# A change to a kernel

A Trainium2 kernel in Tile. Each change is traced through the code before it is run; then its result is given, and at the end why.

## The inputs

From the reference program:

~~~python
D_MODEL = 1024
BATCH = 1
SEQ = 256
DEPTH = 1
GRID_W = 64
CTX_LEN = 256
ATTN_WIDTH = 512
N_HEADS = 8
N_KV_HEADS = 2
HEAD_DIM = ATTN_WIDTH // N_HEADS
KV_REP = N_HEADS // N_KV_HEADS
KV_WIDTH = N_KV_HEADS * HEAD_DIM
CONV_WIDTH = D_MODEL - ATTN_WIDTH
CONV_HEADS = 8
CONV_K = 3
MIX_WIDTH = ATTN_WIDTH + CONV_WIDTH
IN_COLS = ATTN_WIDTH + 2 * KV_WIDTH + 3 * CONV_WIDTH
ROPE_THETA = 10000.0
ROPE_AXIS_DIM = HEAD_DIM // 2
ROPE_FREQS = ROPE_AXIS_DIM // 2
Q_BLOCK = 128
N_GROUPS = 4
EXPERTS_PER_GROUP = 8
N_EXPERTS = N_GROUPS * EXPERTS_PER_GROUP
TOP_K = 2
D_EXPERT = 768
MOE_BLOCK = 128
N_MOD = 6
EPS = 1e-6
CHUNK = 64
D_FF = 2816
FFN_RES_WEIGHT = 0.5
ADA_SUBLAYERS = 3
ADA_WIDTH = ADA_SUBLAYERS * 3 * D_MODEL
MLA_HEADS = 8
MLA_Q_RANK = 256
MLA_KV_RANK = 128
MLA_NOPE = 64
MLA_ROPE = 32
MLA_V = 64
CA_HEADS = 8
CA_HEAD_DIM = 64
CA_LEFT_CHUNKS = 8
CA_BAND = CA_LEFT_CHUNKS + 1
MAX_REL_DIST = 256
CA_WIDTH = CA_HEADS * CA_HEAD_DIM
NEG_INF = -1e30
def setup_inputs(seed=0):
    out = dict(first_inputs(seed))
    for name, value in second_inputs(seed + 1).items():
        if name != "x":
            out[name + "_2"] = value
    return out
def setup_inputs(seed=0):
    import zlib
    import numpy as np
    out = dict(_drawn_inputs(seed))
    spreads = {}
    factors = {'norm1_g': 4.949,
     'q_norm_g': 8.0,
     'k_norm_g': 8.0,
     'attn_out_g': 6.32,
     'conv_out_g': 8.0,
     'norm2_g': 4.715,
     'final_g': 2.836,
     'mla_q_norm_2': 8.0,
     'mla_kv_norm_2': 2.829,
     'rel_bias_2': 4.384,
     'ffn2_norm_2': 3.848}
    for name, (base, spread) in spreads.items():
        noise = np.random.default_rng([zlib.crc32(name.encode()), seed]).standard_normal(out[name].shape)
        drawn = base * np.exp(spread * noise) if base else spread * noise
        out[name] = __import__('jax').numpy.asarray(drawn.astype(out[name].dtype))
    for name, factor in factors.items():
        out[name] = (out[name] * factor).astype(out[name].dtype)
    return out
~~~

## The kernel

This version passes the check below. Parts that the changes do not touch are left out, as marked.

~~~python
import math
from contextlib import ExitStack
import numpy as np
import concourse.bass as bass
import concourse.tile as tile
from concourse import mybir
from concourse.bass import ds
from concourse._compat import with_exitstack
F32 = mybir.dt.float32
F32R = mybir.dt.float32r
I32 = mybir.dt.int32
AF = mybir.ActivationFunctionType
OP = mybir.AluOpType
AX = mybir.AxisListType
PSUM = bass.MemoryType.PSUM
DRAM = bass.MemoryType.DRAM
P = 128
D = 1024
KD = D // P
T = 256
# ... lines 21 to 59 left out
    I = inputs
# ... lines 61 to 89 left out
def tile_kernel(ctx: ExitStack, tc: tile.TileContext, A: dict, out: bass.AP):
    nc = tc.nc
    SB = dict(reuse_waits="tile")
    psum = {}
    def cut(**tags):
# ... lines 95 to 99 left out
        psum["pool"] = psum["stack"].enter_context(
            tc.tile_pool(name="psum_" + "_".join(tags), bufs=1, space=PSUM, **SB))
# ... lines 102 to 106 left out
    def mm_bank(name="mm"):
# ... lines 108 to 111 left out
    def split(hi, lo, src, eng=None):
        nc.scalar.copy(hi, src)
        (eng or nc.vector).tensor_tensor(lo, src, hi.bitcast(F32), op=OP.subtract)
# ... lines 115 to 118 left out
    keep = ctx.enter_context(tc.tile_pool(name="keep", bufs=1))
    small = ctx.enter_context(tc.tile_pool(name="small", bufs=2))
# ... lines 121 to 134 left out
    ones = keep.tile([P, P], F32, name="ones")
    nc.gpsimd.memset(ones, 1.0)
# ... lines 137 to 139 left out
    X = keep.tile([P, 2, D], F32, name="X")
# ... lines 141 to 146 left out
    def wide(shape, tag, name=None):
        return wides["pool"].tile(shape, F32, tag=tag, bufs=dict(tmp=2, dg=4, full=2, sq=4)[tag], name=name or tag)
    def load_part(pool, W, part):
        raws = []
        for q in range(2):
# ... lines 152 to 154 left out
            raws.append(raw)
        return raws
# ... lines 157 to 160 left out
    def gemv_steps(raws, sT, bias=None, R=None):
        ps = mm_bank("gv")
        if R is None:
            R = wide([P, 512], "tmp", "R")
        if bias is not None:
            r, row = bias
            for j in range(4):
                nc.tensor.matmul(ps[32 * j:32 * j + 32, :256], ones[r:r + 1, 0:32], row[:, 256 * j:256 * j + 256],
                                 start=True, stop=False, tile_position=(r, 32 * j))
        for k in range(KD):
            for j in range(4):
                nc.tensor.matmul(ps[32 * j:32 * j + 32, :256], sT[:, k, :],
                                 raws[k // 4][:, k % 4, 256 * j:256 * j + 256],
                                 start=(bias is None and k == 0), stop=(k == KD - 1), tile_position=(0, 32 * j))
# ... lines 175 to 177 left out
    def all_sums(acc):
        ps = mm_bank("gv")
        R = wide([P, 512], "tmp", "R")
        for j in range(4):
            nc.tensor.matmul(ps[32 * j:32 * j + 32, :256], ones[:, 0:32], acc[:, 256 * j:256 * j + 256],
                             start=True, stop=True, tile_position=(0, 32 * j))
# ... lines 184 to 192 left out
    def gemv_mod(R, dst, b, g=None, col=0):
        nc.vector.tensor_tensor(jh(dst), gemv_cols(R)[:, :, col:col + 97:32], jh(b), op=OP.add)
        if g is not None:
            nc.vector.scalar_tensor_tensor(dst, dst, 1.0, g, op0=OP.add, op1=OP.mult)
    def gemv_modp(R, dst, b, g=None):
        R, m = R[:, 0:256], R[:, 256:512]
        qk = lambda a: a.rearrange("p (q k) -> p q k", k=KD)
        nc.vector.tensor_tensor(qk(m), qk(R), ka("dsel")[:, :, None].to_broadcast([P, 32, KD]), op=OP.mult)
        nc.vector.tensor_reduce(dst, m.rearrange("p (q k) -> p k q", k=KD), axis=AX.X, op=OP.add)
        nc.vector.tensor_tensor(dst, dst, b, op=OP.add)
        if g is not None:
# ... lines 204 to 207 left out
    def row_sums_steps(raws, s, acc, brow=None):
        nc.scalar.activation(acc, raws[0][:, 0], AF.Copy, scale=s[:, 0:1])
        if brow is not None:
            r, row = brow
            nc.vector.tensor_tensor(acc[r:r + 1], acc[r:r + 1], row, op=OP.add)
        for k in range(1, KD):
            nc.vector.scalar_tensor_tensor(acc, raws[k // 4][:, k % 4], s[:, k:k + 1], acc, op0=OP.mult, op1=OP.add)
# ... lines 215 to 220 left out
    def sum_bcast_steps(acc):
        for n in range(2):
            ns = slice(512 * n, 512 * n + 512)
            ps = mm_bank("bc")
            nc.tensor.matmul(ps, ones, acc[:, ns], start=True, stop=True)
            nc.scalar.copy(acc[:, ns], ps)
            yield n
    def keep_warm(n, src, bank=acc_bank):
        ps = bank("warm")
        for i in range(n):
            nc.tensor.matmul(ps[:, 0:src.shape[-1]], ident, src, start=True, stop=True)
    dry = small.tile([P, 1], F32, name="dry", bufs=1)
    junk = small.tile([P, 512], mybir.dt.bfloat16, name="junk", bufs=1)
    def sumsq(dst, src):
        nc.scalar.activation(junk[:, 0:src.shape[-1]], src, AF.Square, accum_out=dst)
    def diag(r):
        dg = wide([P, P], "dg")
        nc.vector.tensor_scalar(dg, ident, r, None, op0=OP.mult)
        return dg
    def row_rstd(x, r=None):
        s2 = small.tile([P, 2], F32, tag="s2", bufs=4, name="s2")
        if r is None:
            r = small.tile([P, 1], F32, tag="rs", bufs=4, name="rs")
        sumsq(s2[:, 0:1], x[:, 0:512])
        nc.vector.tensor_scalar(s2[:, 0:1], s2[:, 0:1], 1.0 / D, EPS, op0=OP.mult, op1=OP.add)
        sumsq(s2[:, 1:2], x[:, 512:1024])
        nc.scalar.activation(r, s2[:, 1:2], AF.Sqrt, bias=s2[:, 0:1], scale=1.0 / D)
        nc.vector.reciprocal(r, r)
        return r
    def scale_split(hi, lo, src, sc, sh, pool_lo=False):
        full = wide([P, T], "full")
        nc.scalar.activation(hi, src, AF.Identity, bias=sh, scale=sc)
        nc.vector.tensor_scalar(full, src, sc, sh, op0=OP.mult, op1=OP.add)
        (nc.gpsimd if pool_lo else nc.vector).tensor_tensor(lo, full, hi.bitcast(F32), op=OP.subtract)
    def norm_banks(*tags):
        return [bank(tag, "xT") for tag in tags]
    def norm_T(banks, x, t, n, s2=None):
        if s2 is not None:
            sumsq(s2[:, t, n:n + 1], x[:, t, 512 * n:512 * n + 512])
        for k in range(4 * n, 4 * n + 4):
            o = (k % 2) * T + t * P
            nc.tensor.transpose(banks[k // 2][:, o:o + P], x[:, t, k * P:(k + 1) * P], ident)
    def rstd(r, s2, t):
        nc.vector.tensor_scalar(s2[:, t, 0:1], s2[:, t, 0:1], 1.0 / D, EPS, op0=OP.mult, op1=OP.add)
# ... lines 265 to 271 stand in the diff
        fulls = []
        for k in range(KD + 1):
            if k < KD:
                full = wide([P, T], "full")
                o = (k % 2) * T
                nc.vector.scalar_tensor_tensor(full, banks[k // 2][:, o:o + T], scol[:, k:k + 1], rbs,
                                               op0=OP.mult, op1=OP.mult)
                nc.scalar.activation(hi[:, k], full, AF.Identity, bias=bcol[:, k:k + 1])
                fulls.append(full)
            if k:
                j = k - 1
                nc.vector.scalar_tensor_tensor(lo[:, j], fulls[j], bcol[:, j:j + 1], hi[:, j].bitcast(F32),
                                               op0=OP.add, op1=OP.subtract)
    g_keep = ctx.enter_context(tc.tile_pool(name="g_keep", bufs=1, **SB))
    GT2 = g_keep.tile([P, D], F32, name="GT2")
    GS2 = g_keep.tile([P, D], F32, name="GS2")
    SH2 = g_keep.tile([P, D], F32, name="SH2")
    G1 = g_keep.tile([P, D], F32, name="G1")
    R5 = GT2[:, 768:1024]
    gs2p = g_keep.tile([P, KD], F32, name="gs2p")
    sh2p = g_keep.tile([P, KD], F32, name="sh2p")
    rs = g_keep.tile([P, 2], F32, name="rs")
    open_wide()
    st_ak = ExitStack()
    ak = st_ak.enter_context(tc.tile_pool(name="ak", bufs=1, **SB))
    wgr = ak.tile([P, KD, 36], F32, name="wgr")
    Lc = ak.tile([P, 36], F32, name="Lc")
    def ka(name):
        o, n = _COLS[name]
        return KA[:, o - N_KEEP:o - N_KEEP + n]
    GT1 = G1
    R4 = GS2[:, 0:512]
# ... lines 304 to 308 left out
    KA = ak.tile([P, CONST.shape[1] - N_KEEP], F32, name="KA")
# ... lines 310 to 313 left out
    vtok = GT2[:, T:T + 512].rearrange("p (a d) -> p a d", a=4)
    rinv = GT2[:, 0:T]
# ... lines 316 to 321 left out
    nc.sync.dma_start(X, A["x"][0].rearrange("(t p) d -> p t d", p=P))
# ... lines 323 to 329 left out
    nc.vector.tensor_copy(sT2, sc2_[:, :, None].to_broadcast([P, KD, 32]))
    for i in range(2):
        nc.vector.tensor_copy(sT1[:, :, 16 * i:16 * i + 16], S24[:, 8 * i:8 * i + 8, None].to_broadcast([P, 8, 16]))
    big = a1.tile([P, 16, T], F32, name="big")
    xT = big.rearrange("p (k s) t -> p k s t", s=2)
    for s_, src in ((0, C), (1, X)):
        dg = [diag(row_rstd(src[:, t])) for t in range(2)]
        for k in range(0, KD, 2):
            ps = mm_bank("xT")
            for kk in range(2):
                for t in range(2):
                    nc.tensor.matmul(ps[:, kk * T + t * P:kk * T + (t + 1) * P],
                                     src[:, t, (k + kk) * P:(k + kk + 1) * P], dg[t], start=True, stop=True)
            nc.scalar.copy(xT[:, k:k + 2, s_], ps.rearrange("p (k t) -> p k t", k=2))
    cols = a1.tile([P, 2, 2, KD], F32, name="cols")
    for part in range(2):
        R = gemv(parts.pop(part), sT1)
        v = gemv_cols(R)
        keep_warm((28, 14)[part], R[:, 0:P], mm_bank)
# ... lines 349 to 374 left out
    def head_stats(tiles, pool):
        ps = mm_bank("hs")
        for i, sq in enumerate(tiles):
            nc.tensor.matmul(ps[32 * i:32 * i + 32, :T], ka("ind"), sq, start=True, stop=True,
                             tile_position=(0, 32 * i))
# ... lines 380 to 383 left out
    def head_bcast(i, n):
        ps = mm_bank("hb")
        nc.tensor.matmul(ps[:, :T], ka(f"bsel{i}")[0:32 * n], rinv[0:32 * n], start=True, stop=True)
        return ps[:, :T]
    def square(src, eng=None):
        sq = wide([P, T], "sq")
        if eng is None:
# ... lines 391 to 394 left out
    def rope(dst, src, cos, sin, pool):
        ps = mm_bank("sw")
# ... lines 397 to 409 left out
    for i, h in ((0, hx), (1, hc)):
        kvs = [mm_bank("kv") for s_ in range(2)]
# ... lines 412 to 423 left out
    def q_tile(i):
        ps = mm_bank("q")
# ... lines 426 to 430 left out
    def q_stack(i, src):
        for half in range(2):
            nat, oth = slice(64 * half, 64 * half + 64), slice(64 - 64 * half, 128 - 64 * half)
            nc.scalar.copy(qs_[nat, 4 * half + i], src[nat])
            nc.vector.tensor_tensor(qs_[oth, 4 * half + i], src[nat], qs_[nat, 4 * half + i].bitcast(F32),
                                    op=OP.subtract)
# ... lines 437 to 439 left out
    def k_stack(c, src):
        cs = slice(c * T, (c + 1) * T)
        for half in range(2):
            nat, oth = slice(64 * half, 64 * half + 64), slice(64 - 64 * half, 128 - 64 * half)
            nc.scalar.copy(khh[nat, half, cs], src[nat])
            nc.scalar.copy(khh[oth, half, cs], src[nat])
            nc.vector.tensor_tensor(klz[nat, half, cs], src[nat], khh[nat, half, cs].bitcast(F32), op=OP.subtract)
    for half in range(2):
        oth = slice(64 - 64 * half, 128 - 64 * half)
        nc.vector.tensor_scalar(klz[oth, half], ones[oth, 0:1].to_broadcast([64, 512]), 0.0, None, op0=OP.mult)
# ... lines 450 to 476 left out
    for g in (1, 2, 0):
        raw = raw_g.pop(g)
        for i in range(4):
# ... lines 480 to 483 left out
            ps = mm_bank("g")
# ... lines 485 to 522 left out
    def load_wo(q, n):
        ns = slice(n * 512, (n + 1) * 512)
# ... lines 525 to 552 left out
    cut(S=3, o=1, tp=2, mm=2)
    st_at = ExitStack()
    at = st_at.enter_context(tc.tile_pool(name="at", bufs=1, **SB))
    sqs, pes, PTs = [], [], []
    def scores(i, t, half):
        S = bank("S", "S")
# ... lines 559 to 563 left out
        nc.vector.tensor_reduce(nm[:, 0:1], S, axis=AX.X, op=OP.max, negate=True)
        nc.vector.tensor_tensor(nm[:, 0:1], nm[:, 0:1], r, op=OP.mult)
        pe = at.tile([P, 512], F32, tag="pe", bufs=4, name="pe")
        nc.scalar.activation(pe, S, AF.Exp, bias=nm[:, 0:1], scale=r, accum_out=nm[:, 1:2])
# ... lines 568 to 586 left out
    ws = KA[:, oc:oc + KD * 36].rearrange("p (k n) -> p k n", k=KD)
# ... lines 588 to 590 left out
    def meanwhile():
        yield from merge_steps(cv, 4, "conv_out_g", cv_sq)
        for n in range(2):
            ps = mm_bank("g1")
# ... lines 595 to 599 left out
        nc.vector.tensor_tensor(ws, wgr, sh2c[:, :, None].to_broadcast([P, KD, 36]), op=OP.mult)
        gemv_mod(R4, gs2c, gcol("b_mod4"), gcol("norm2_g"))
        gemv_modp(R4, gs2p, gcol("b_mod4p"), gcol("norm2_gp"))
        nc.vector.tensor_tensor(wgr, wgr, gs2c[:, :, None].to_broadcast([P, KD, 36]), op=OP.mult)
        yield
        rows = row_sums_steps(parts.pop(6), sc2_, SH2)
        for k in gemv_steps(parts.pop(5), sT1, brow(3), R5):
            if k is not None:
                next(rows, None)
            yield
        ps = mm_bank("lc")
        for k in range(KD):
            nc.tensor.matmul(ps[:, 0:36], ones, ws[:, k], start=(k == 0), stop=(k == KD - 1))
# ... lines 613 to 616 left out
    more = meanwhile()
# ... lines 618 to 630 left out
    def add_acc(t, n, acc, gate, scale=1.0, eng=nc.vector):
        ns = slice(n * 512, (n + 1) * 512)
        tmp = wide([P, 512], "tmp")
        nc.vector.scalar_tensor_tensor(tmp, acc, scale, gate[:, ns], op0=OP.mult, op1=OP.mult)
        eng.tensor_tensor(X[:, t, ns], X[:, t, ns], tmp, op=OP.add)
# ... lines 636 to 638 left out
    def logits(n):
        if n == 0:
            Lp.extend((mm_bank("Lp"), bank("o", "Lp")))
        for t in range(2):
            sumsq(s2[:, n, t:t + 1], X[:, t, 512 * n:512 * n + 512])
        for t in range(2):
            ps = tp_bank("xT2")
            for kk in range(4):
                k = 4 * n + kk
                nc.tensor.transpose(ps[:, kk * P:(kk + 1) * P], X[:, t, k * P:(k + 1) * P], ident)
# ... lines 649 to 657 left out
    for n in range(2):
        ns = slice(n * 512, (n + 1) * 512)
        accs = [bank("S", f"wo{t}") for t in range(2)]
        ws = []
        for a, k in enumerate(order):
# ... lines 663 to 665 left out
            ws.append((a, k, wh, wl))
            if a != 6:
                for t in range(2):
                    ts = slice(t * P, (t + 1) * P)
                    for b, kk, wh, wl in ws:
                        mm3(accs[t], mhi[:, kk, ts], mlo[:, kk, ts], wh, wl, b == 0, b == 7)
                ws = []
            if n == 1 and a == 2:
                logits(0)
            elif n == 1 and a == 5:
                logits_mm(0)
                nc.scalar.activation(dry, X[:, 1, 0:1], AF.Sqrt, bias=eps, scale=0.0)
# ... lines 678 to 715 left out
    B = tabs.tile([P, 8, T], F32, name="B")
    COS = tabs.tile([P, T], F32, name="COS")
    SIN = tabs.tile([P, T], F32, name="SIN")
    m_keep = st_e.enter_context(tc.tile_pool(name="m_keep", bufs=1, **SB))
    slot = m_keep.tile([P, 2, 32], F32, name="slot")
    Wt = m_keep.tile([P, 2, 32], F32, name="Wt")
# ... lines 722 to 725 left out
    me = st_e.enter_context(tc.tile_pool(name="me", bufs=2, **SB))
# ... lines 727 to 734 left out
    keep_warm(12, X[:, 1, 0:P], mm_bank)
# ... lines 736 to 738 left out
    V.tensor_reduce(m1g[:, :, :, None], ge(Le), axis=AX.X, op=OP.max)
    V.tensor_reduce(gmax, Lg, axis=AX.X, op=OP.max)
    V.tensor_tensor(ge(eq), ge(Le), m1g[:, :, :, None].to_broadcast([P, 2, 4, 8]), op=OP.is_equal)
    V.tensor_tensor(eg, Lg, gmax.to_broadcast([P, 2, 4]), op=OP.is_equal)
    V.tensor_tensor(ge(eq), ge(eq), rev[:, None, None, 24:32].to_broadcast([P, 2, 4, 8]), op=OP.mult)
    V.tensor_tensor(eg, eg, rev[:, None, 0:4].to_broadcast([P, 2, 4]), op=OP.mult)
    V.tensor_reduce(vm[:, :, :, None], ge(eq), axis=AX.X, op=OP.max)
    V.tensor_reduce(vg, eg, axis=AX.X, op=OP.max)
    V.tensor_tensor(ge(A1), ge(eq), vm[:, :, :, None].to_broadcast([P, 2, 4, 8]), op=OP.is_equal)
    V.tensor_tensor(ne, eg, vg.to_broadcast([P, 2, 4]), op=OP.not_equal)
    other = ne[:, :, :, None].to_broadcast([P, 2, 4, 8])
    V.scalar_tensor_tensor(ge(Lm), other, NEG, ge(Le), op0=OP.mult, op1=OP.add)
    V.scalar_tensor_tensor(L2, A1, 2 * NEG, Lm, op0=OP.mult, op1=OP.add)
    V.tensor_reduce(m2, L2, axis=AX.X, op=OP.max)
    for t in range(2):
        V.scalar_tensor_tensor(eq[:, t], L2[:, t], m2[:, t], rev, op0=OP.is_equal, op1=OP.mult)
    V.tensor_reduce(v2, eq, axis=AX.X, op=OP.max)
# ... lines 756 to 758 left out
    rk = mm_bank("rk")
    nc.tensor.matmul(rk[:, 0:32], kc("tri"), A12[:, 0], start=True, stop=True)
    nc.tensor.matmul(rk[:, 32:64], kc("tri"), A12[:, 1], start=True, stop=False)
    nc.tensor.matmul(rk[:, 32:64], ones, A12[:, 0], start=False, stop=True)
    V.scalar_tensor_tensor(slot, A12, -1000.0, rk[:, 0:64].rearrange("p (t e) -> p t e", t=2), op0=OP.mult, op1=OP.add)
    def weights():
        for t in range(2):
            nc.tensor.matmul(rk[:, 64:96], ones, A12[:, t], start=(t == 0), stop=(t == 1))
        e4, gw, m1, e2, w1, W2, cm = (st(n) for n in (4, 1, 1, 1, 1, 32, 1))
        V.tensor_tensor(e4, Lg, gmax.to_broadcast([P, 2, 4]), op=OP.subtract)
        nc.scalar.activation(e4, e4, AF.Exp)
        V.tensor_reduce(m1, Lm, axis=AX.X, op=OP.max)
        V.tensor_tensor(e2, m2, m1, op=OP.subtract)
        nc.scalar.activation(e2, e2, AF.Exp)
        V.tensor_reduce(gw, e4, axis=AX.X, op=OP.add)
        V.reciprocal(gw, gw)
        V.tensor_scalar(w1, e2, 1.0, None, op0=OP.add)
        V.reciprocal(w1, w1)
        V.tensor_tensor(w1, w1, gw, op=OP.mult)
        V.tensor_tensor(e2, e2, w1, op=OP.mult)
        V.tensor_tensor(A12, A12, A1m, op=OP.subtract)
        V.tensor_tensor(Wt, A1m, w1.to_broadcast([P, 2, 32]), op=OP.mult)
        V.tensor_tensor(W2, A12, e2.to_broadcast([P, 2, 32]), op=OP.mult)
        V.tensor_tensor(Wt, Wt, W2, op=OP.add)
        cm = cm[:, 0]
        V.tensor_reduce(cm, rk[:, 64:96], axis=AX.X, op=OP.max)
        V.tensor_scalar(cm, cm, -16.5, 1.0 / 32, op0=OP.add, op1=OP.mult)
        V.tensor_copy(nblk, cm)
    FG = SH2
    yas = [GS2, G1]
    macc = [[acc_bank(f"macc{t}{n}") for n in range(2)] for t in range(2)]
    Xp = X.rearrange("p t (q k) -> p t k q", k=KD)
    def prep(g):
        oh = me.tile([P, 2, 4, 32], F32, name="oh")
        ohr = me.tile([P, 2, 4, 32], F32, name="ohr", bufs=1)
        for t in range(2):
            nc.vector.tensor_tensor(oh[:, t], slot[:, t, 4 * g:4 * g + 4, None].to_broadcast([P, 4, 32]),
                                    iota[:, None, :].to_broadcast([P, 4, 32]), op=OP.is_equal)
            nc.vector.tensor_scalar(ohr[:, t], oh[:, t], rs[:, t:t + 1], None, op0=OP.mult)
        xg = me.tile([P, KD, P], F32, name="xg", bufs=1)
        for n in range(2):
            ps = mm_bank("xg")
            for kk in range(4):
                k = 4 * n + kk
                for t in range(2):
                    nc.tensor.matmul(ps[:, kk * P:(kk + 1) * P], Xp[:, t, k], ohr[:, t],
                                     start=(t == 0), stop=(t == 1))
# ... lines 806 to 813 stand in the diff
            nc.tensor.transpose(tp[:, t * P:(t + 1) * P], oh[:, t].rearrange("p a s -> p (a s)"), ident)
        nc.vector.tensor_copy(ws, tp[:, :T])
        return ws
    def load_bias():
        rb = A["rel"]
        nc.sync.dma_start(B, bass.AP(tensor=rb.tensor, offset=rb.offset, ap=[[1, P], [512, 8], [1, T]]))
    def turn_bias():
        for h in range(0, 8, 2):
            ps = mm_bank("bw")
            nc.tensor.matmul(ps, kc("anti"), B[:, h:h + 2].rearrange("p h t -> p (h t)"), start=True, stop=True)
            nc.vector.tensor_copy(B[:, h:h + 2], ps.rearrange("p (h t) -> p h t", h=2))
        nc.vector.tensor_tensor(B[:, :, 192:256], B[:, :, 192:256],
                                kc("mask")[:, None, :].to_broadcast([P, 8, 64]), op=OP.add)
    def angles():
        V = nc.vector
        pi = GT2[:, 0:T].bitcast(I32)
        pos = A["positions_2"]
        nc.sync.dma_start(pi, bass.AP(tensor=pos.tensor, offset=pos.offset, ap=[[0, P], [1, T]]))
        ang, n = COS, SIN
        V.tensor_copy(ang, pi)
        V.tensor_scalar(ang, ang, kc("invf"), None, op0=OP.mult)
        V.tensor_scalar(n, ang, 1.0 / (2 * math.pi), None, op0=OP.mult)
        V.tensor_copy(pi, n)
        V.tensor_copy(n, pi)
        c1 = 6.28125
        c2 = float(np.float32(math.floor((2 * math.pi - c1) * 2 ** 20) / 2 ** 20))
        c3 = 2 * math.pi - c1 - c2
        for c in (c1, c2, c3):
            V.scalar_tensor_tensor(ang, n, -c, ang, op0=OP.mult, op1=OP.add)
        V.tensor_scalar(ang, ang, 3.1415925, -3.1415925, op0=OP.min, op1=OP.max)
        nc.scalar.activation(SIN, ang, AF.Sin)
        V.tensor_scalar(SIN, SIN, kc("sgn"), None, op0=OP.mult)
        V.scalar_tensor_tensor(ang, ang, -1.0, ang, op0=OP.mult, op1=OP.max)
        V.tensor_scalar(ang, ang, -1.0, math.pi / 2, op0=OP.mult, op1=OP.add)
        nc.scalar.activation(COS, ang, AF.Sin)
    def load_fg():
        nc.sync.dma_start(FG, A["final_g"][None, :].to_broadcast([P, D]))
    tables = {1: load_bias, 2: load_fg, 3: turn_bias, 4: angles}
    keep_warm(6, slot.rearrange("p t e -> p (t e)"), mm_bank)
    nxt = prep(0)
    weights()
    for g in range(8):
        xg, oh = nxt
        ya = yas[g % 2]
        for a in range(4):
            e = 4 * g + a
# ... lines 860 to 871 stand in the diff
            for t in range(2):
                for n in range(2):
# ... lines 874 to 883 stand in the diff
    nc.scalar.activation(dry, work[1][:, 0, 0:1], AF.Sqrt, bias=eps, scale=0.0)
    st_e.close()
    open_wide()
    r1 = tabs.tile([P, 2], F32, name="r1")
    tail(ctx, tc, nc, A, out, dict(
        X=X, small=small, kc=kc, ident=ident, gcol=gcol, sc2_=sc2_, row_sums=row_sums, sum_cols=sum_cols, sum_bcast=sum_bcast, B=B, COS=COS, SIN=SIN,
# ... lines 890 to 896 stand in the diff
            row = w(k)
            for j in range(4):
# ... lines 899 to 910 stand in the diff
            nc.tensor.matmul(y[32 * j:32 * j + 32, 0:256], hT[:, b], row[:, 256 * j:256 * j + 256],
                             start=(b == 0), stop=(b == 5), tile_position=(0, 32 * j))
    for j in range(4):
        nc.vector.tensor_tensor(dsts[j], y[32 * j:32 * j + 32, 0:256],
                                gain[32 * j:32 * j + 32], op=OP.mult)
def overflow(tc, nc, places, nblk, A, Xp, rs, gs2p, sh2p, slot, Wt, iota, ident, macc, gain, mm_bank, tp_bank):
    Wg, Wu, Wd = A["w_gate"][0], A["w_up"][0], A["w_down"][0]
    row, B, COS, SIN = places
    y = B[0:32, 0:4].rearrange("p h t -> p (h t)")
    xg = B[:, 4].rearrange("p (k s) -> p k s", k=KD)
    ws = B[0:32, 5]
    work = B[:, 6, 0:192], *(a.rearrange("p (b c) -> p b c", b=6) for a in (B[:, 7, 0:192], COS[:, 0:192]))
    base, sl, wt = SIN[:, 0:1], SIN[:, 2:4], SIN[:, 4:6]
    oh, ow, ohr = (SIN[:, 64 * i:64 * i + 64].rearrange("p (t s) -> p t s", t=2) for i in (1, 2, 3))
    n = nc.values_load(nblk[0:1, 0:1], min_val=0, max_val=7)
    with tc.If(n > 0):
        with tc.For_i(0, 32, 1) as e:
            nc.vector.memset(base, 0.0)
            with tc.For_i(0, n, 1):
                nc.vector.tensor_scalar(base, base, 32.0, None, op0=OP.add)
                nc.vector.tensor_scalar(sl, slot[:, :, ds(e, 1)].rearrange("p t e -> p (t e)"), base, None,
                                        op0=OP.subtract)
                nc.vector.tensor_copy(wt, Wt[:, :, ds(e, 1)].rearrange("p t e -> p (t e)"))
                for t in range(2):
                    nc.vector.tensor_scalar(oh[:, t], iota, sl[:, t:t + 1], None, op0=OP.is_equal)
                    nc.vector.tensor_scalar(ow[:, t], oh[:, t], wt[:, t:t + 1], None, op0=OP.mult)
                    nc.vector.tensor_scalar(ohr[:, t], oh[:, t], rs[:, t:t + 1], None, op0=OP.mult)
                ps = mm_bank("oxg")
                for k in range(KD):
                    for t in range(2):
                        nc.tensor.matmul(ps[:, 32 * k:32 * k + 32], Xp[:, t, k], ohr[:, t],
                                         start=(t == 0), stop=(t == 1))
                for k in range(KD):
                    nc.scalar.activation(xg[:, k], ps[:, 32 * k:32 * k + 32], AF.Identity, bias=sh2p[:, k:k + 1],
                                         scale=gs2p[:, k:k + 1])
                tp = tp_bank()
                for t in range(2):
                    nc.tensor.transpose(tp[0:32, t * P:(t + 1) * P], ow[:, t], ident)
                nc.vector.tensor_copy(ws, tp[0:32, :T])
                def rows(W, w):
                    v = W[ds(e, 1)].rearrange("e (p k) n -> p (e k) n", p=P)
                    def load(k):
                        piece = row[:, 0:w]
# ... lines 954 to 956 left out
                expert(nc, work, mm_bank, xg, rows(Wg, 768), rows(Wu, 768), rows(Wd, D),
                       [y[:, 256 * j:256 * j + 256] for j in range(4)], gain)
                for t in range(2):
                    for c in range(2):
                        nc.tensor.matmul(macc[t][c], ws[:, t * P:(t + 1) * P], y[:, c * 512:(c + 1) * 512],
                                         start=False, stop=False)
def tail(ctx, tc, nc, A, out, H):
    SB, X, small, B, COS, SIN = (H[n] for n in ("SB", "X", "small", "B", "COS", "SIN"))
    kc, ident, gcol, eps = H["kc"], H["ident"], H["gcol"], H["eps"]
    norm_banks, norm_T, norm_rows, norm_out, rstd, sumsq, ones = (H[n] for n in (
        "norm_banks", "norm_T", "norm_rows", "norm_out", "rstd", "sumsq", "ones"))
    rope, mm3, split, diag, square, add_acc = (H[n] for n in ("rope", "mm3", "split", "diag", "square", "add_acc"))
    mm_bank, tp_bank, acc_bank, load_cols = (H[n] for n in ("mm_bank", "tp_bank", "acc_bank", "load_cols"))
    cut, bank = H["cut"], H["bank"]
# ... lines 971 to 975 left out
    mods, G1, G2 = H["mods"], H["G1"], H["GT2"]
# ... lines 977 to 1015 left out
    def gate_up(w, banks=None):
        if banks is None:
            pg = mm_bank("pg")
# ... lines 1019 to 1028 left out
    def ffn(Wi, Wo, gate, plan, rate, then, first=None, pre=None, last=None):
        with tc.tile_pool(name="ffn", bufs=2, side="right", **SB) as fp:
            accs = [[acc_bank(f"dn{t}{n}") for n in range(2)] for t in range(2)]
            raws = {}
            places = dict(wh=([P, KD, 2, P], F32R), sg=([P, T], F32), gh=([P, T], F32R), gl=([P, T], F32R),
                          rawd=([P, 2, D], F32), dh=([P, D], F32R), dl=([P, D], F32R), wl=([P, KD, 2, P], F32R))
            order = places if pre is None else ("wh", "wl", "rawd", "sg", "gh", "gl", "dh", "dl")
# ... lines 1036 to 1038 left out
            def load(c, raw=None):
# ... lines 1040 to 1042 left out
                raws[c] = raw, rd
            def wtile():
                return ftile("wh"), ftile("wl")
            def split_up(w, c, f, s, eng=None):
                split(w[0][:, :, s], w[1][:, :, s], raws[c][0][:, :, s, f * P:(f + 1) * P], eng)
            ahead_of = {}
            def up_w(c, f):
                if f == 0:
                    load(c)
                wt = ahead_of[c, f] = wtile()
                for s in range(2):
                    split_up(wt, c, f, s)
            def up(c, f, between=None):
                if pre is not None and c == 0 and 2 * f < len(pre[1]):
                    pg = pre[1][2 * f:2 * f + 2]
                else:
                    if (c, f) not in ahead_of:
                        up_w(c, f)
                    wt = ahead_of.pop((c, f))
                    pg = gate_up([(wt[0][:, :, s], wt[1][:, :, s]) for s in range(2)], ("acc", "acc") if c + f == 0 else None)
                if c + f == 0:
                    up_w(*((0, 1) if pre is None else (1, 0)))
                if between is not None:
                    between()
                sg, gh, gl = ftile("sg"), ftile("gh"), ftile("gl")
                nc.scalar.activation(sg, pg[0], AF.Silu)
                V.tensor_tensor(sg, sg, pg[1], op=OP.mult)
                split(gh, gl, sg)
                if between is not None:
                    nc.scalar.activation(dry, sg[:, 0:1], AF.Sqrt, bias=eps, scale=0.0)
                return gh, gl
            def down_w(c, f):
                dh, dl = ftile("dh"), ftile("dl")
                split(dh, dl, raws[c][1][:, f])
                return dh, dl
            def down(c, f, gh, gl, dh, dl, t, n):
                ts, ns = slice(t * P, (t + 1) * P), slice(n * 512, (n + 1) * 512)
                mm3(accs[t][n], gh[:, ts], gl[:, ts], dh[:, ns], dl[:, ns],
                    c == 0 and f == 0, c == 10 and f == 1)
            if pre is None:
                wt = ahead_of[0, 0] = wtile()
# ... lines 1084 to 1091 stand in the diff
            else:
                load(0, pre[0])
            todo, extra, sums, ws, more = [], None, [], [], []
            def ending():
                ws.extend(down_w(*d) for d in ((10, 0), (10, 1)))
                if last is not None:
                    more.append(last(wtile))
                    next(more[0])
            for c in range(11):
                for f in range(2):
                    todo.append((c, f) + up(c, f, ending if c + f == 11 else None))
                    if len(todo) > 1 and c + f < 11:
                        d = todo.pop(0)
                        w = down_w(*d[0:2])
                        for t in range(2):
                            for n in range(2):
                                down(*d, *w, t, n)
                    for done in sums:
                        done()
                    sums.clear()
                    if c == 1 and f == 0 and first is not None:
                        first()
                    if c == 9 and f == 1 and last is not None:
                        first_mix.append(load_cols(0, 416, W, ring))
                    if c > 0:
                        extra = extra or ada(plan, fp)
                        for i in range(rate):
                            done = next(extra, None)
                            if done:
                                sums.append(done)
            for m in more:
                next(m)
            with tc.manual_schedule(engines=CHAIN):
                for t in range(2):
                    for n in range(2):
                        for d, w in zip(todo, ws):
                            down(*d, *w, t, n)
                        add_acc(t, n, accs[t][n], gate, 0.5, nc.gpsimd if last is None and t == 0 else V)
# ... lines 1130 to 1132 left out
    macc, FG, wide, r1, dry, keep_warm = (H[n] for n in ("macc", "FG", "wide", "r1", "dry", "keep_warm"))
    rt = small.tile([P, 2], F32, name="rt", bufs=1)
# ... lines 1135 to 1138 left out
    def closing():
        for t in range(2):
            V.tensor_scalar(X[:, t], X[:, t], r1[:, t:t + 1], None, op0=OP.mult)
    def ahead(t, n, tags=("mm", "mm", "mm", "tp"), rb="acc"):
# ... lines 1143 to 1145 left out
        norm_T(nb["banks"], X, t, n, s2)
        if i in {}:
            keep_warm({}[i], X[:, t, 512 * n:512 * n + 128])
        if i == 2:
            rstd(rt[:, 0:1], s2, 0)
        elif i == 3:
            nb["rb"] = bank(rb, "rb")
            norm_rows(nb["rb"], rt[:, 0:1], 0)
            rstd(rt[:, 1:2], s2, 1)
            norm_rows(nb["rb"], rt[:, 1:2], 1)
            keep_warm(14, X[:, t, 512 * n:512 * n + 128])
            nb["i"] = -1
    def mixed(scol, bcol):
        norm_out(nb["banks"], nb["rb"], scol, bcol, hh, hl)
    W = A["w_in_2"][0]
    first_mix = []
    def lead(wtile):
# ... lines 1163 to 1166 left out
        for k in range(KD):
            split(kv4[0][:, k], kv4[1][:, k], raw[:, k, None, 384:416].to_broadcast([P, 4, 32]))
# ... lines 1169 to 1180 left out
            first_mix.append(ps)
    run = ffn(A["ffn1_w_in_2"][0], A["ffn1_w_out_2"][0], G1, [
        ("gate", 2, G1), ("cols", 3, 2, None), ("cols", 4, 3, "mix_norm_2"), ("gate", 5, G2), ("cols", 6, 4, None),
        ("cols", 7, 5, "ffn2_norm_2")], 3, ahead, closing, last=lead)
    next(run)
    next(run)
    with tc.manual_schedule(engines=CHAIN):
        banks = norm_banks("mm", "mm", "mm", "tp")
        def start(t, n):
            ns = slice(n * 512, (n + 1) * 512)
            V.tensor_tensor(X[:, t, ns], macc[t][n], FG[:, ns], op=OP.mult)
            sumsq(sa[:, t, n:n + 1], macc[t][n])
            norm_T(banks, X, t, n)
        def sq_v(t):
            sq = wide([P, 512], "tmp")
            V.scalar_tensor_tensor(sq, X[:, t, 512:1024], 1.0, X[:, t, 512:1024], op0=OP.mult, op1=OP.mult,
                                   accum_out=s2[:, t, 1:2])
        def sums(t):
            a, b = sa[:, t, 0:1], sa[:, t, 1:2]
            V.tensor_tensor(a, a, b, op=OP.add)
            V.tensor_scalar(b, a, EPS / D, EPS * EPS, op0=OP.mult, op1=OP.add)
            V.scalar_tensor_tensor(b, s2[:, t, 1:2], 1.0 / D, b, op0=OP.mult, op1=OP.add)
            nc.scalar.activation(rt[:, t:t + 1], s2[:, t, 0:1], AF.Sqrt, bias=b, scale=1.0 / D)
        start(0, 0)
        start(0, 1)
        sq_v(0)
        sumsq(s2[:, 0, 0:1], X[:, 0, 0:512])
        start(1, 0)
        sums(0)
        start(1, 1)
        sq_v(1)
        sumsq(s2[:, 1, 0:1], X[:, 1, 0:512])
# ... lines 1213 to 1220 stand in the diff
            nc.scalar.activation(r1[:, t:t + 1], sa[:, t, 0:1], AF.Sqrt, bias=eps, scale=1.0 / D)
        V.reciprocal(r1, r1)
    tc.no_sync_barrier()
    next(run, None)
    cut(acc=3, mm=2, po=1, tp=2)
    st_mp = ExitStack()
    mp = st_mp.enter_context(tc.tile_pool(name="mix", bufs=1, **SB))
    oB = [mp.tile([P, 4, T], F32R, name=n) for n in ("oBh", "oBl")]
    cq = mp.tile([P, 4, T], F32, name="cq")
    ck = mp.tile([P, 4, T], F32, name="ck")
    sga = mp.tile([P, KD, T], F32, name="sga")
    vA, vB = (H[n].rearrange("p (t n) -> p t n", t=2) for n in ("GS2", "SH2"))
    def wpair(shape=(KD, P)):
        return [mp.tile([P] + list(shape), F32R, tag=t, bufs=3, name=t) for t in ("wh", "wl")]
    def project(raw, c, dst, M=P):
        for i in range(M // P):
            wh, wl = wpair()
            split(wh, wl, raw[:, :, c + i * P:c + (i + 1) * P])
            for k in range(KD):
                mm3(dst[:, i * T:(i + 1) * T], wh[:, k], wl[:, k], hh[:, k], hl[:, k], k == 0, k == KD - 1)
    def halves(ps):
        return ps.rearrange("p (a t) -> p a t", a=2)
    def fillers():
        for dst, c0 in ((cq, 416), (ck, 928)):
            raw = load_cols(c0, 512, W, ring)
            for i in range(2):
                ps = acc_bank("cqk")
                project(raw, 256 * i, ps, 256)
                nc.scalar.activation(dst[:, 2 * i:2 * i + 2], halves(ps), AF.Copy, scale=0.125 if dst is cq else 1.0)
                yield
        raw = load_cols(1440, 512, W, ring)
        ps = [acc_bank("cv") for t in range(2)]
        for k in range(0, KD, 2):
            wh, wl = wpair((2, 512))
            split(wh, wl, raw[:, k:k + 2])
            for kk in range(2):
                for t in range(2):
                    ts = slice(t * P, (t + 1) * P)
# ... lines 1259 to 1297 left out
    ps = mm_bank("lm")
    nc.tensor.matmul(ps[:, :T], ones, square(lat[:, 2], nc.gpsimd), start=True, stop=True)
    sq = [square(lat[:, i], nc.gpsimd) for i in range(2)]
    for t in range(2):
        for i in range(2):
            nc.tensor.matmul(ps[:, T + t:T + t + 1], sq[i][:, t * P:(t + 1) * P], ones[:, 0:1],
# ... lines 1304 to 1315 left out
    for i in range(2):
        ps = acc_bank("qp")
        for k in range(2):
            for a in range(4):
                nc.tensor.matmul(ps[32 * a:32 * a + 32, :T], uq[:, k, 4 * i + a, 64:96], lat[:, k],
                                 start=(k == 0), stop=(k == 1), tile_position=(0, 32 * a))
# ... lines 1322 to 1327 left out
    for i in range(4):
        ps = acc_bank("qn")
        for k in range(2):
            for a in range(2):
                nc.tensor.matmul(ps[64 * a:64 * a + 64, 0:T], uq[:, k, 2 * i + a, 0:64], lat[:, k],
                                 start=(k == 0), stop=(k == 1), tile_position=(0, 64 * a))
        for a in range(2):
            nc.tensor.matmul(ps[64 * a:64 * a + 64, T:2 * T], ukv[:, 2 * i + a, 0:64], lat[:, 2],
                             start=True, stop=True, tile_position=(0, 64 * a))
# ... lines 1337 to 1345 left out
    SEG = ((0, slice(0, P)), (1, slice(P, P + T)))
    def weigh(i, score, bias, scale=None):
        pes = []
        for a in range(2):
            h = 2 * i + a
            S = mm_bank("S")
# ... lines 1352 to 1357 left out
            V.tensor_reduce(m3[:, 0:3], src.rearrange("p (a k) -> p a k", a=3), axis=AX.X, op=OP.max, negate=True)
            V.tensor_tensor(m3[:, 1:2], m3[:, 1:2], m3[:, 2:3], op=OP.min)
            if scale is not None:
                V.tensor_tensor(m3[:, 0:2], m3[:, 0:2], scale, op=OP.mult)
            for t, cs in SEG:
                nc.scalar.activation(pe[:, cs], src[:, cs], AF.Exp, bias=m3[:, t:t + 1],
                                     scale=1.0 if scale is None else scale[:, t:t + 1],
# ... lines 1365 to 1370 left out
    def attend(i, pes, v, o):
# ... lines 1372 to 1380 left out
        for kt in range(2):
            for a in range(2):
                h = 2 * i + a
                hp = slice(64 * a, 64 * a + 64)
                if kt == 0:
                    nc.tensor.matmul(po[hp, 0:T], v[:, 0, h * 64:h * 64 + 64], PTs[a][:, 0:T],
                                     start=True, stop=False, tile_position=(0, 64 * a))
                else:
                    nc.tensor.matmul(po[hp, P:T], v[:, 1, h * 64:h * 64 + 64], PTs[a][:, T:384],
                                     start=False, stop=True, tile_position=(0, 64 * a))
# ... lines 1391 to 1402 left out
    def score_b(h):
        hp = slice(64 * (h % 2), 64 * (h % 2) + 64)
# ... lines 1405 to 1422 left out
    for br, (Wb, o) in enumerate(((A["w_branch_a_2"][0], oA), (A["w_branch_b_2"][0], oB))):
        raw = ring.tile([P, 4, D], F32, tag="raw", name="raw")
        nc.sync.dma_start(raw, Wb.rearrange("(k p) n -> p k n", p=P))
        for i in range(4):
# ... lines 1427 to 1433 left out
            ii = slice(2 * i, 2 * i + 2)
# ... lines 1435 to 1438 left out
    raws = []
    for n in range(2):
        raw = ring.tile([P, KD, 512], F32, tag="raw", name="raw")
        nc.sync.dma_start(raw, A["w_out_2"][0][:, 512 * n:512 * n + 512].rearrange("(k p) n -> p k n", p=P))
        raws.append(raw)
    pre = [load_up(A["ffn2_w_in_2"][0], 0), []]
    for n in range(2):
        accs = [acc_bank(f"wo{t}") for t in range(2)]
        ws = []
        for k in range(0, KD, 2):
            wh, wl = wpair((2, 512))
            split(wh, wl, raws[n][:, k:k + 2])
            ws += [(k + kk, wh[:, kk], wl[:, kk]) for kk in range(2)]
            if n == 1 and k == KD - 4:
                continue
            for t in range(2):
                ts = slice(t * P, (t + 1) * P)
                for kk, wh, wl in ws:
                    mm3(accs[t], hh[:, kk, ts], hl[:, kk, ts], wh, wl, kk == 0, kk == KD - 1)
            ws = []
# ... lines 1459 to 1475 left out
    fg = H["GT2"]
    def close(t, n):
        ns = slice(512 * n, 512 * n + 512)
        sumsq(s2[:, t, n:n + 1], X[:, t, ns])
        if t == 1:
            rstd(rt[:, n:n + 1], s2, n)
            if n == 0:
                nc.gpsimd.tensor_tensor(X[:, t, ns], X[:, t, ns], fg[:, ns], op=OP.mult)
        if t + n == 2:
            for i in range(2):
                r = rt[:, i:i + 1]
                V.reciprocal(r, r)
                for m in (1, 0):
                    ms = slice(512 * m, 512 * m + 512)
                    if i == 1 and m == 0:
                        nc.scalar.activation(X[:, i, ms], X[:, i, ms], AF.Copy, scale=r)
                    else:
                        V.scalar_tensor_tensor(X[:, i, ms], X[:, i, ms], r, fg[:, ms], op0=OP.mult, op1=OP.mult)
                    nc.sync.dma_start(out[0, i * P:(i + 1) * P, ms], X[:, i, ms])
    nc.scalar.dma_start(fg, A["final_norm_2"][None, :].to_broadcast([P, D]))
# ... lines 1496 to 1522 left out
~~~

## The check

Each version is built for the chip and then run in the instruction-level simulator with its race detector on. The run must end, and the outputs must be finite and agree with the reference within bounds. A version can fail by a data race, a semaphore race, a deadlock, NaN or inf, wrong values, a read of memory that it has not written, or a refusal by the build. The simulator fills memory that was never written with NaN and refuses most reads of bytes that still belong to an earlier tile. Tile gives a tile its slot at its first write; tiles of one tag take their slots in the order in which the code first writes them, while other ready work may be reordered; a deadlock over slots is found when the kernel is built.

## Change 1, to the kernel above

~~~diff
--- before.py
+++ after.py
@@ -265,7 +265,9 @@
         nc.scalar.activation(r, s2[:, t, 1:2], AF.Sqrt, bias=s2[:, t, 0:1], scale=1.0 / D)
     def norm_rows(rb, r, t):
         nc.vector.reciprocal(r, r)
-        nc.tensor.matmul(rb[:, t * P:(t + 1) * P], ones, diag(r), start=True, stop=True)
+        dg = diag(r)
+        nc.tensor.matmul(rb[:, t * P:(t + 1) * P], ones, dg, start=True, stop=True)
+        return dg
     def norm_out(banks, rb, scol, bcol, hi, lo):
         rbs = wide([P, T], "sq", "rbs")
         nc.scalar.copy(rbs, rb[:, 0:T])
@@ -806,8 +808,12 @@
                 nc.scalar.activation(xg[:, k], ps[:, kk * P:(kk + 1) * P], AF.Identity, bias=sh2p[:, k:k + 1],
                                      scale=gs2p[:, k:k + 1])
         return xg, oh
-    def back(g, oh):
-        nc.gpsimd.tensor_tensor(oh, oh, Wt[:, :, 4 * g:4 * g + 4, None].to_broadcast([P, 2, 4, 32]), op=OP.mult)
+    def back(g, oh, one=None):
+        if one is not None:
+            for t in range(2):
+                nc.vector.tensor_copy(oh[:, t], one[:, t, None].to_broadcast([P, 4, 32]))
+        else:
+            nc.gpsimd.tensor_tensor(oh, oh, Wt[:, :, 4 * g:4 * g + 4, None].to_broadcast([P, 2, 4, 32]), op=OP.mult)
         ws = me.tile([P, T], F32, name="ws")
         tp = tp_bank()
         for t in range(2):
@@ -860,12 +866,27 @@
             wg, wu, wd = (lambda k, h=[pieces.pop(0) for i in range(2)], n=n: h[k // n][:, k % n]
                           for n in (4, 4, 3))
             work = me.tile([P, 192], F32, name="sg"), *(me.tile([P, 6, 32], F32, name=n) for n in ("h", "hT"))
+            last = e == 31
             expert(nc, work, mm_bank, xg[:, :, 32 * a:32 * a + 32], wg, wu, wd,
-                   [ya[32 * a:32 * a + 32, 256 * j:256 * j + 256] for j in range(4)], R5)
+                   None if last else [ya[32 * a:32 * a + 32, 256 * j:256 * j + 256] for j in range(4)],
+                   g5 if last else R5, yl if last else None, (lambda n: keep_warm(n, X[:, 1, 0:P], mm_bank)) if last else None)
             for i in range(6):
                 load_piece()
             if a == 1:
                 ws = back(g, oh)
+                if g == 7:
+                    ws4 = back(g, me.tile([P, 2, 4, 32], F32, name="oh"), oh[:, :, 3])
+                    yl, g5 = me.tile([P, 512], F32, name="xg", bufs=1), GT2[:, 0:512]
+                    for s in range(4):
+                        for i in range(2):
+                            j = s // 2 * 2 + i
+                            nc.vector.tensor_copy(g5[32 * s:32 * s + 32, 256 * i:256 * i + 256],
+                                                  R5[32 * j:32 * j + 32])
+            if g == 7 and a == 2:
+                for t in range(2):
+                    for n in range(2):
+                        nc.tensor.matmul(macc[t][n], ws[0:96, t * P:(t + 1) * P],
+                                         ya[0:96, n * 512:(n + 1) * 512], start=False, stop=False)
             if a == 3 and g < 7:
                 nxt = prep(g + 1)
         if g == 2:
@@ -874,10 +895,17 @@
                     nc.tensor.matmul(macc[t][n], ident, X[:, t, n * 512:(n + 1) * 512], start=False, stop=False)
         if g in tables:
             tables[g]()
+        if g == 7:
+            for t in range(2):
+                for n in range(2):
+                    ss = slice(64 * n, 64 * n + 64)
+                    nc.tensor.matmul(macc[t][n], ws4[ss, t * P:(t + 1) * P], yl[ss], start=False, stop=True,
+                                     tile_position=(64 * n, 0))
+            break
         for t in range(2):
             for n in range(2):
                 nc.tensor.matmul(macc[t][n], ws[:, t * P:(t + 1) * P], ya[:, n * 512:(n + 1) * 512],
-                                 start=(g == 0), stop=(g == 7))
+                                 start=(g == 0), stop=False)
         if g == 0:
             overflow(tc, nc, (SH2, B, COS, SIN), nblk, A, Xp, rs, gs2p, sh2p, slot, Wt, iota, ident, macc, R5,
                      mm_bank, tp_bank)
@@ -890,7 +918,7 @@
         load_part=load_part, ones=ones, row_rstd=row_rstd, norm_T=norm_T, norm_banks=norm_banks, norm_rows=norm_rows, norm_out=norm_out, rstd=rstd, sumsq=sumsq, rope=rope, mm3=mm3, split=split, mm_bank=mm_bank,
         tp_bank=tp_bank, acc_bank=acc_bank, eps=eps, load_cols=load_cols, SB=SB, diag=diag, macc=macc, dry=dry, keep_warm=keep_warm, FG=FG, wide=wide, r1=r1,
         sh_f1=sh_f1, sc_f1=sc_f1, square=square, mods=mods, G1=G1, GT2=GT2, GS2=GS2, SH2=SH2, add_acc=add_acc, cut=cut, bank=bank))
-def expert(nc, work, mm_bank, xg, wg, wu, wd, dsts, gain):
+def expert(nc, work, mm_bank, xg, wg, wu, wd, dsts, gain, whole=None, warm=None):
     gu = mm_bank("gu")
     for s, w in ((0, wg), (1, wu)):
         for k in range(KD):
@@ -899,12 +927,25 @@
                 nc.tensor.matmul(gu[32 * j:32 * j + 32, 192 * s:192 * s + 192], xg[:, k],
                                  row[:, 192 * j:192 * j + 192], start=(k == 0), stop=(k == KD - 1),
                                  tile_position=(0, 32 * j))
+            if warm and k in (3, 7):
+                warm(10)
     sg, h, hT = work
     nc.scalar.activation(sg, gu[:, 0:192], AF.Silu)
     nc.vector.tensor_tensor(h.rearrange("p b c -> p c b"), sg.rearrange("p (c b) -> p c b", b=6),
                             gu[:, 192:384].rearrange("p (c b) -> p c b", b=6), op=OP.mult)
     nc.vector.transpose(hT.rearrange("p b c -> p (b c)"), h.rearrange("p b c -> p (b c)"))
     y = mm_bank("y")
+    if whole is not None:
+        for b in range(6):
+            row, i = wd(b), b % 2
+            for n in range(2):
+                s = 2 * n + i
+                nc.tensor.matmul(y[32 * s:32 * s + 32], hT[:, b], row[:, 512 * n:512 * n + 512],
+                                 start=(b < 2), stop=(b >= 4), tile_position=(0, 32 * s))
+            if b == 2:
+                warm(4)
+        nc.vector.tensor_tensor(whole, y, gain, op=OP.mult)
+        return
     for b in range(6):
         row = wd(b)
         for j in range(4):
@@ -1084,8 +1125,9 @@
                 load(0)
                 yield
                 nc.gpsimd.tensor_copy(wt[0][:, :, 0], raws[0][0][:, :, 0, 0:P])
-                nc.gpsimd.tensor_tensor(wt[1][:, :, 0], raws[0][0][:, :, 0, 0:P], wt[0][:, :, 0].bitcast(F32),
-                                        op=OP.subtract)
+                for k in range(0, KD, 2):
+                    nc.gpsimd.tensor_tensor(wt[1][:, k:k + 2, 0], raws[0][0][:, k:k + 2, 0, 0:P],
+                                            wt[0][:, k:k + 2, 0].bitcast(F32), op=OP.subtract)
                 yield
                 split_up(wt, 0, 0, 1, nc.gpsimd)
                 yield
@@ -1213,8 +1255,7 @@
         rb = acc_bank("rb")
         norm_rows(rb, rt[:, 0:1], 0)
         sums(1)
-        norm_rows(rb, rt[:, 1:2], 1)
-        keep_warm(24, X[:, 1, 512:640])
+        keep_warm(8, norm_rows(rb, rt[:, 1:2], 1))
         next(run)
         norm_out(banks, rb, H["sc_f1"], H["sh_f1"], hh, hl)
         for t in range(2):
~~~

### Trace

1. The diff, in order.
- `norm_rows`: names the `dg` tile and returns it.
- `back`: takes an optional `one`, and then fills `oh` by two vector copies. Tags `oh`, `ws`, and a tp bank.
- Main loop: expert 31 gets `dsts=None`, `g5`, `yl` and a `warm` lambda. At `a == 1` of g=7 come `ws4`, `yl` (tag `xg`) and `g5 = GT2[:, 0:512]`. At `a == 2` come four matmuls over 96 rows into `macc`.
- End of g=7: four 64-row matmuls with `tile_position=(64 * n, 0)`, then `break`. The older loop now always has `stop=False`.
- `expert`: `whole` and `warm`, extra mm banks, and another layout of `y`.
- `ffn`: one Pool subtract is cut into four.
- Tail: `keep_warm(24, X...)` becomes `keep_warm(8, norm_rows(...))`.

2. `norm_rows`. `ident` times `dg` of shape [128,128] goes into an acc bank, and the number of acc banks used is as before. `dg` was written in `diag` before either matmul. The tag has 4 buffers and this stretch uses two tiles. The caller in `ahead` ignores the return value. Nothing here changes a result.

3. `back(7, oh)` then `back(7, new, oh[:, :, 3])`. The first call multiplies `oh` in place on Pool by `Wt`, so `oh[:, :, 3]` is [128,2,32], already weighted by expert 31. `one[:, t, None]` is [128,1,32], broadcast to [128,4,32], and both t are written, so the new tile is full before its transposes. It transposes into four stacked copies of the 32 slots: `ws4[32s + r, token]` is the weight of slot r for each s.

4. Slots of `oh` and `ws`. Pool `me` has `bufs=2`. Tiles of `oh`: g=6, g=7 (made in `prep(7)` at g=6, a=3), then the new one. The new one needs the slot of g=6, whose last reads are the transposes in `back(6)` at a=1. Tiles of `ws`: g=6, g=7, `ws4`. The g=6 tile is last read by the `macc` matmuls ending g=6, which precede. No later tile of either tag follows, so `ws` of g=7 survives to a=2.

5. Does `yl` overwrite `xg` while experts 30 and 31 read it? Tag `xg` has `bufs=1`, [128,8,128] F32 = 4096 bytes per partition against 2048 for `yl`. The `tile()` call comes at a=1, but the slot is given at the first write, `nc.vector.tensor_tensor(whole, y, gain, ...)`, at the end of expert 31. That depends on `y`, which depends on `hT`, thus on `gu`, the last consumer of `xg`. No cycle, and no early overwrite.

6. `g5` in GT2 columns 0 to 511. `R5` is columns 768 to 1023, disjoint. `angles()` at g=4 uses columns 0 to 255 as `pi`, finished three groups before. `vtok` and `rinv` belong to attention. The tail writes `G2 = GT2` later, by tracked accesses of the same tile. The loops write for s=0: i=0 from j=0, i=1 from j=1; s=1: the same j; s=2 and 3: j=2 and 3. All 128 partitions and 512 columns are written. Each copy has one SBUF input, so the two-input quadrant hang the Trainium skill describes for VectorE does not arise.

7. Expert 31's arithmetic. Strip s = 2n + i receives blocks b with b % 2 = i and columns 512n to 512n+511. First trips: b=0 starts strips 0 and 2; b=1 starts strips 1 and 3; b=2 and 3 accumulate; b=4 and 5 stop. Each strip is its own 32-partition quadrant. The Trainium skill's PSUM page says a first matmul clears bits only in the quadrants written, so b=1's start leaves strips 0 and 2 alone. Gain: column 512n + 256i' needs gain strip j = 2n + i'; `g5[32s.., 256i']` holds R5 strip `s // 2 * 2 + i'`, equal, and with the same row inside the strip. Width 512 F32 is exactly one bank. `y` from PSUM with `g5` from SBUF is one PSUM input, legal. Every byte of `y` read was written.

8. Closing sum. `macc[t][n]` adds `ws4[64n:64n+64]` by `yl[64n:64n+64]`: strips 2n and 2n+1, the two halves of b for columns 512n. That yields expert 31's full contribution. Experts 28 to 30 come from rows 0:96 at a=2, after expert 30 has written `ya[64:96]`. Rows 96:128 of `ya`, no longer written for g=7, are not read. `break` skips the ordinary g=7 product, so nothing is counted twice, and `overflow` runs only at g=0.

9. Do row tiles collide in a bank? Row tile 0 writes `macc[t][0]`, row tile 64 writes `macc[t][1]`: different banks, each once. The preceding write to each was the 96-row one, which shares rows of the array with either 64-row tile and is in another tiling mode. K=96 begins at row 0, with output at partition 0. Start flags stay False after g=0, so no partial sum is cleared.

10. mm banks in expert 31. `gu` is held while four warm tiles are taken in turn, then `y`, then one warm tile. Could a warm tile wait on `gu`, and `gu` on the matmuls behind it? The bank count stands in left-out lines. With a free slot beside `gu`, each warm tile ends with its own ten matmuls and is reusable. Before that, only `y` of expert 30 must drain through its vector multiplies, which do not need expert 31. Nor does a wait pin the rest: other ready matmuls for `gu` may go ahead. At b=2 `gu` has already been read, since `hT` needs it, so its bank is free for the last warm tile. The unread warm result touches nothing, and X is stable until the tail.

11. Names. `yl` and `g5` are bound at g=7, a=1, and the conditional expressions take them only for e=31. `ws4` is bound before its use, and `work` survives the `break` for the `dry` activation.

12. Pool split: k = 0, 2, 4, 6 covers all 8 blocks of `wt[1][:, :, 0]`, the same operands as before. Each slice is in the partitions its core wrote in the copy, SBUF only.

13. Weighing. The riskiest new accesses are `yl` in the single `xg` slot, closed by its first write standing behind `gu`, and the changing row tiles on `macc`, closed by separate banks. What remains is the unseen bank count behind step 10 and the builder's view of K=96. The forecast is that the version passes.

Verdict before the run: it passes the check (chance of passing: 85 in 100).

### Result

The version passed the check.

## Why change 1 passed

A near version failed with a data race:

~~~text
PsumBankConflict: PSUM bank conflict (core 0): PE WRITE(macc00_2147) and the earlier PE WRITE(macc00_2147) both use PSUM bank 3, partitions 0-31, and nothing orders them: the earlier instruction is PE instruction #4176 and engine PE is only synchronized with PE instructions through #4175. PSUM collision: two Tensor Engine matmuls from different row tiles (stationary operands at SBUF partitions 0 and 32, tiling mode 32x128) write the same PSUM bank quadrant (partitions 0-127 and 0-127) without ordering. The PE array runs different row tiles of one tiling mode concurrently; on trn2 this is NRT error 1004 (PSUM_COLLISION) at 4 or more fp32 columns per matmul and silently wrong sums at 1-2 colum [cut]
~~~

From that version to this one (the hunks that bear on the fault; 2 others are left out):

~~~diff
--- before.py
+++ after.py
@@ -877,5 +877,10 @@
                 if g == 7:
                     ws4 = back(g, me.tile([P, 2, 4, 32], F32, name="oh"), oh[:, :, 3])
-                    yl = me.tile([P, T], F32, name="xg", bufs=1)
+                    yl, g5 = me.tile([P, 512], F32, name="xg", bufs=1), GT2[:, 0:512]
+                    for s in range(4):
+                        for i in range(2):
+                            j = s // 2 * 2 + i
+                            nc.vector.tensor_copy(g5[32 * s:32 * s + 32, 256 * i:256 * i + 256],
+                                                  R5[32 * j:32 * j + 32])
             if g == 7 and a == 2:
                 for t in range(2):
@@ -892,12 +897,9 @@
             tables[g]()
         if g == 7:
-            for i in range(2):
-                for t in range(2):
-                    for n in range(2):
-                        j = 2 * n + (t + i) % 2
-                        js = slice(32 * j, 32 * j + 32)
-                        nc.tensor.matmul(macc[t][n][:, 256 * (j % 2):256 * (j % 2) + 256],
-                                         ws4[js, t * P:(t + 1) * P], yl[js], start=False, stop=(i == 1),
-                                         tile_position=(32 * j, 0))
+            for t in range(2):
+                for n in range(2):
+                    ss = slice(64 * n, 64 * n + 64)
+                    nc.tensor.matmul(macc[t][n], ws4[ss, t * P:(t + 1) * P], yl[ss], start=False, stop=True,
+                                     tile_position=(64 * n, 0))
             break
         for t in range(2):
@@ -934,4 +936,15 @@
     nc.vector.transpose(hT.rearrange("p b c -> p (b c)"), h.rearrange("p b c -> p (b c)"))
     y = mm_bank("y")
+    if whole is not None:
+        for b in range(6):
+            row, i = wd(b), b % 2
+            for n in range(2):
+                s = 2 * n + i
+                nc.tensor.matmul(y[32 * s:32 * s + 32], hT[:, b], row[:, 512 * n:512 * n + 512],
+                                 start=(b < 2), stop=(b >= 4), tile_position=(0, 32 * s))
+            if b == 2:
+                warm(4)
+        nc.vector.tensor_tensor(whole, y, gain, op=OP.mult)
+        return
     for b in range(6):
         row = wd(b)
~~~

The change was most likely to break at the closing sum of expert 31, where row-tiled matmuls add into the `macc` banks. The deciding rule is in the Trainium skill's PSUM page and in the message: different row tiles must not write one PSUM bank at the same time without ordering.

Here `ss = slice(64 * n, 64 * n + 64)` and `macc[t][n]` use the same `n`. Row tile 0 therefore writes only `macc[t][0]` and row tile 64 only `macc[t][1]`. Each of the four banks gets one closing write. The 96-row writes at `a == 2` come earlier, in another tiling mode.

The near version ran `j = 2 * n + (t + i) % 2` over `i`. `macc[0][0]` received j=0 (columns 0 to 255, row tile 0) at i=0 and j=1 (columns 256 to 511, row tile 32) at i=1. The columns are disjoint but the bank is the same. The message names `macc00_2147` twice, bank 3, and stationary operands at partitions 0 and 32.

The new layout of `y` makes the 64-row form possible. Strips 2n and 2n+1 hold the two block halves of all 512 columns, so one K=64 matmul sums both. On a chip this version was not run.

The trace in hindsight. The forecast was right. Step 9 decided it: it asked whether row tiles share a bank and closed on one closing write per `macc[t][n]`. Steps 7 and 8 supply the layout that makes one write enough. Step 10 rested on the left-out mm bank count, and step 13 left open the builder's view of K=96; the pass settles both for the build and simulator, not for a chip.

To carry over: when small-K matmuls of one tiling mode with different row `tile_position` values accumulate, list for each PSUM bank quadrant which row tiles write it; disjoint columns do not separate them, so each bank quadrant needs one row tile or an ordering between the writes.
